# A change to a kernel

A Trainium2 kernel in Tile for eight cores. Each change is traced through the code before it is run; then its result is given, and at the end why.

## The inputs

From the reference program:

~~~python
D_MODEL = 1024
BATCH = 1
SEQ = 1024
DEPTH = 1
GRID_W = 64
N_MEM = 256
BRANCH_W = 256
N_BRANCH = 5
NA_HEADS = 4
NA_HD = 64
NA_KH = 8
NA_KW = 16
DA_HEADS = 4
DA_QK = 32
DA_V = 64
Q_BLOCK = 128
ALIBI_BASE = 8.0
POOL_WINDOWS = (2, 4, 8, 16)
POOL_GROUPS = 4
POOL_GC = 64
SG_CHUNK = 128
SG_GROUPS = 4
SG_GC = 64
MEM_HEADS = 4
MEM_HD = 64
N_SLABS = 15
SLAB_COLS = N_SLABS * BRANCH_W
IN_COLS = SLAB_COLS + N_BRANCH * D_MODEL
EPS = 1e-6
kernel_name = "gated_parallel_hybrid_encoder"
_first_inputs = setup_float32
_narrow_inputs = setup_float32
~~~

The reference program's inputs, by name, type and shape, before any split over the cores:

~~~text
x: bfloat16 [1, 1024, 1024]
mem: bfloat16 [1, 256, 1024]
norm_g: bfloat16 [1, 1024]
w_in: bfloat16 [1, 1024, 8960]
b_gate: bfloat16 [1, 5, 1024]
a_qn_g: bfloat16 [1, 64]
a_kn_g: bfloat16 [1, 64]
a_rpb: bfloat16 [1, 4, 15, 31]
b_qn_g: bfloat16 [1, 32]
b_kn_g: bfloat16 [1, 32]
b_lam_q1: bfloat16 [1, 32]
b_lam_k1: bfloat16 [1, 32]
b_lam_q2: bfloat16 [1, 32]
b_lam_k2: bfloat16 [1, 32]
b_sub_g: bfloat16 [1, 64]
c_w: bfloat16 [1, 4, 64, 64]
c_scale: bfloat16 [1, 256]
d_ln_g: bfloat16 [1, 256]
d_ln_b: bfloat16 [1, 256]
d_ws: bfloat16 [1, 4, 128, 128]
d_bs: bfloat16 [1, 4, 128]
m_norm_g: bfloat16 [1, 1024]
m_wkv: bfloat16 [1, 1024, 512]
m_qn_g: bfloat16 [1, 64]
m_kn_g: bfloat16 [1, 64]
w_branch: bfloat16 [1, 5, 256, 1024]
w_out: bfloat16 [1, 1024, 1024]
~~~

## The kernel

This version passes the check below. Parts that the changes do not touch are left out, as marked.

~~~python
import numpy as np
import concourse.bass as bass
from concourse import mybir
from concourse.libnrt import get_dma_mask_from_physical
from concourse.replica_groups import CoreAddress, logical_to_physical_core_id
BF = mybir.dt.bfloat16
F32 = mybir.dt.float32
FH = mybir.dt.float16
A = mybir.AluOpType
AF = mybir.ActivationFunctionType
X = mybir.AxisListType.X
EPS = 1e-6
NEG = -1e30
PAD = 8
U0 = 896
ALIAS = {"wout": "xt", "MK": "xt", "tg": "wS", "acc": "mt", "wBd": "memT", "pmT": "wkv"}
SIZE = {"xt": 8192, "wS": 6144, "mt": 2048, "memT": 2048, "wkv": 1024}
def input_shard_spec():
    return {}
def _tables():
    mask = np.full((2, 128, 4, 12, 64), NEG, np.float32)
    for half in range(2):
# ... lines 23 to 48 left out
def kernel(tc, ins, outs):
# ... lines 50 to 57 left out
    scratch = nc.dram_tensor("rpb_pad", [24, 160], BF)
    def rv(eng, expr, lo, hi):
        return nc.s_assert_within(eng.snap(expr), lo, hi, skip_runtime_bounds_check_because="partition id is below 8")
    sp, act, pool_e = nc.sync, nc.scalar, nc.gpsimd
    p_sp = sp.partition_id()
# ... lines 63 to 65 left out
    pe_half = rv(nc.tensor, pe_c & 1, 0, 1)
# ... lines 67 to 74 left out
    EN = mybir.EngineType
    with ExitStack() as es:
        es.enter_context(tc.manual_schedule(engines={EN.PE, EN.Activation, EN.DVE, EN.Pool, EN.SP}))
        cp = es.enter_context(tc.sbuf_pool(name="cp", bufs=1))
        wk = es.enter_context(tc.sbuf_pool(name="wk", bufs=2))
        pp = es.enter_context(tc.psum_pool(name="pp", bufs=1))
        def psum(tag, shape, dt=F32, bufs=1):
            return pp.tile(shape, dt, name=tag, tag=tag, bufs=bufs)
        def mm():
            return psum("mm", [128, 512], F32, 2)
        def mmt(dt):
            return psum("mm", [128, 1024], dt, 2)
        def ss():
            return psum("s", [128, 1024], F32, 2)
        def tps():
            return psum("tp", [128, 1024], BF, 1)
        shared = {}
        def const(name, shape, dt):
            tag = ALIAS.get(name, name)
            if tag in SIZE:
                t = shared.setdefault(tag, None) or cp.tile([128, SIZE[tag]], BF, name=tag, tag=tag)
                shared[tag] = t
                n = int(np.prod(shape[1:])) * (2 if dt == F32 else 1)
                f = t[:, 0:n]
                f = f if dt == BF else f.bitcast(dt)
                if len(shape) == 3:
                    f = f.rearrange("p (a b) -> p a b", a=shape[1])
                if len(shape) == 4:
                    f = f.rearrange("p (a b c) -> p a b c", a=shape[1], b=shape[2])
                if len(shape) == 5:
                    f = f.rearrange("p (a b c d) -> p a b c d", a=shape[1], b=shape[2], c=shape[3])
                return f
            return cp.tile(shape, dt, name=name, tag=tag)
# ... lines 108 to 113 left out
        epsc = const("epsc", [128, 1], F32)
# ... lines 115 to 118 left out
        ht = const("ht", [128, 8, 1024 + 2 * PAD], FH)
        NB = const("NB", [128, 4, 12, 64], BF)
        U = const("U", [128, U0 + 1024], F32)
# ... lines 122 to 127 left out
        sp.dma_start(out=xt[:, 0], in_=xv[:, 0])
        act.dma_start(out=gcol[:, 0], in_=ins["norm_g"][0].rearrange("(a p) -> p a", p=128))
        sp.dma_start(out=xt[:, 1], in_=xv[:, 1])
# ... lines 131 to 134 left out
        ident_b, blk_b, blk64_b, flip_b = (mats[:, i, :] for i in range(4))
        ident_ht = const("ident_h", [128, 128], FH)
        ident_h = ident_ht[:]
        wv = w2[:, 0:3840].rearrange("(a p) (s c) -> p a s c", p=128, c=256)
        def col(eng, src, p0, n, j):
            eng.dma_start(out=cols[p0:p0 + n, j:j + 1], in_=src.rearrange("(p o) -> p o", o=1))
        def load_pair(j, s0, step):
            for i in range(2):
                sp.dma_start(out=wS[:, :, j, i], in_=wv[:, :, s0 + step * i, bass.ds(sp_h * 64, 64)])
        def wpair(k, j):
            return wS[:, k, j].rearrange("p a b -> p (a b)")
        load_pair(1, 1, 4)
        load_pair(0, 0, 4)
        sp.dma_start(out=scratch[bass.ds(4 + 4 * sp_half, 15), 48:79], in_=ins["a_rpb"][0][bass.ds(sp_h, 1)].rearrange("o a b -> (o a) b"))
        sp.dma_start(out=slp[:], in_=t_slope[bass.ds(p_sp, 1), 0].partition_broadcast(128))
        load_pair(2, 2, 4)
        pool_e.iota(U[:], pattern=[[-1, U0 + 1024]], base=U0, channel_multiplier=1, allow_small_or_imprecise_dtypes=True)
        pool_e.memset(ht[:, :, 0:PAD], 0.0)
        pool_e.memset(ht[:, :, 1024 + PAD:], 0.0)
        colf = const("colf", [128, 8], F32)
        ssx = const("ssx", [128, 10], F32)
        rx = const("rx", [128, 10], F32)
        gx = const("gx", [128, 8, 128], BF)
        junk = wk.tile([128, 1024], BF, name="junk", tag="junk", bufs=1)
        kT = const("kT", [128, 1024], FH)
        qT = const("qT", [128, 512], FH)
        v = const("v", [128, 8, 128], BF)
        def row_sq(src, j):
            act.activation(junk[:], src, AF.Square, accum_out=ssx[:, j:j + 1])
            nc.vector.tensor_scalar(ssx[:, j:j + 1], ssx[:, j:j + 1], 1.0 / 1024, EPS, A.mult, A.add)
            pool_e.tensor_tensor(rx[:, j:j + 1], ssx[:, j:j + 1], nhalf[:, 0:1], A.pow)
        def row_scale(src, j):
            nc.vector.tensor_scalar(src.bitcast(FH), src, rx[:, j:j + 1], None, A.mult)
        def x_scale(n):
            row_scale(xt[:, n], n)
            tp = mmt(FH) if n % 3 else psum("tp", [128, 1024], FH, 1)
            tp = tp[:].rearrange("p (k q) -> p k q", k=8)
            for k in range(8):
                nc.tensor.transpose(tp[:, k], xt[:, n, 128 * k:128 * k + 128].bitcast(FH), ident_h)
            return tp
        def kproj(t, ks_):
            for k in ks_:
                nc.tensor.matmul(kp[:, 512 * t:512 * t + 512], lhsT=wpair(k, 1), rhs=ht[:, k, PAD + 512 * t:PAD + 512 * t + 512], start=k == 0, stop=k == 7)
        def vproj(t):
            ps = mm()
            for i in range(4):
                for k in range(8):
                    nc.tensor.matmul(ps[:, 128 * i:128 * i + 128], lhsT=ht[:, k, PAD + 128 * (4 * t + i):PAD + 128 * (4 * t + i) + 128], rhs=wpair(k, 2), start=k == 0, stop=k == 7)
            yield
            nc.vector.tensor_copy(v[:, 4 * t:4 * t + 4].rearrange("p a b -> p (a b)"), ps[:])
        def sq_of(ps, n, lo=0, hi=128):
            sq = wk.tile([128, 512], BF, name="sq", tag="sq")
            act.activation(sq[lo:hi, :n], ps, AF.Square)
            return sq
        small = [(ins["a_kn_g"], 0, 64, 1), (ins["b_kn_g"], 64, 32, 1), (ins["b_kn_g"], 96, 32, 1),
                 (ins["a_qn_g"], 0, 64, 0), (ins["b_qn_g"], 64, 32, 0), (ins["b_qn_g"], 96, 32, 0)]
        kp = ss()
        tps_ = {}
        nc.vector.tensor_copy(gx[:], gcol[:, 0].unsqueeze(2).broadcast_to([128, 8, 128]))
        nc.vector.tensor_copy(ident_ht[:], mats[:, 0])
        for n in range(10):
            if n < 8:
# ... lines 197 to 200 left out
                else:
                    for j, nm in enumerate(("b_lam_q1", "b_lam_k1", "b_lam_q2", "b_lam_k2")):
                        if j // 2 == n - 6:
                            pool_e.dma_start(out=lamb[:, j], in_=ins[nm][0].partition_broadcast(128))
            if 1 <= n <= 8:
                tps_[n - 1] = x_scale(n - 1)
            if n >= 2:
                nc.vector.tensor_tensor(ht[:, :, PAD + 128 * n - 256:PAD + 128 * n - 128], tps_[n - 2], gx[:], A.mult)
            if n == 7:
                kproj(0, range(0, 4))
            if n == 8:
                kproj(0, range(4, 8))
        MK = const("MK", [128, 4, 768], BF)
# ... lines 214 to 217 left out
        bgb = const("bgb", [128, 5], BF)
# ... lines 219 to 223 left out
        bgf = const("bgf", [128, 5], F32)
        wBab = const("wBab", [128, 4, 1024], BF)
        wBcm = const("wBcm", [128, 4, 1024], BF)
        xo = const("xo", [128, 2, 512], BF)
# ... lines 228 to 231 left out
        sp.dma_start(out=MK[:], in_=t_mask[bass.ds(sp_half, 1)].rearrange("o p (t f) -> (o p) t f", t=4))
        load_pair(4, 8, 5)
        sp.dma_start(out=gcol[:, 1], in_=ins["m_norm_g"][0].rearrange("(a p) -> p a", p=128))
        sp.dma_start(out=mt[:], in_=ins["mem"][0].rearrange("(a p) d -> p a d", p=128))
# ... lines 236 to 242 left out
        sp.dma_start(out=bgb[:], in_=ins["b_gate"][0].rearrange("i (s n) -> s n i", n=128)[bass.ds(p_sp, 1)].rearrange("o n i -> (o n) i"))
# ... lines 244 to 246 left out
        xov = x2.rearrange("(half pc r j) n -> pc half j r n", half=2, pc=2, r=8)
        GSET = ((2, 4, 3), (0, 1))
        def load_g(i):
            sp.dma_start(out=wG[:, :, i], in_=gv[:, :, i, bass.ds(p_sp * 128, 128)])
        load_g(2)
        sp.dma_start(out=invt[:], in_=t_inv[bass.ds(p_sp, 1)].rearrange("o f -> (o f)").partition_broadcast(64))
        load_g(4)
        sp.dma_start(out=cwb[:], in_=ins["c_w"][0][bass.ds(sp_h, 1)].rearrange("o c e -> (o c) e"))
        sp.dma_start(out=cols[0:64, 5:6], in_=ins["c_scale"][0].rearrange("(h p) -> h p", p=64)[bass.ds(sp_h, 1)].rearrange("o p -> p o"))
# ... lines 256 to 260 left out
        sp.dma_start(out=wsb[:], in_=ins["d_ws"][0].rearrange("g p s -> p g s"))
        sp.dma_start(out=lng[:, 0], in_=ins["d_ln_g"][0].partition_broadcast(128))
        sp.dma_start(out=lng[:, 1], in_=ins["d_ln_b"][0].partition_broadcast(128))
        sp.dma_start(out=bsb[:], in_=ins["d_bs"][0].rearrange("g p -> p g"))
        for tile_, lo, br in ((wBcm, 0, 2), (wBcm, 64, 4), (wBab, 0, 0), (wBab, 64, 1)):
            sp.dma_start(out=tile_[lo:lo + 64], in_=wbv[br].rearrange("(h p) n -> p h n", p=64))
        own = PAD + pe_half * 512
        act.activation(U[:], U[:], AF.Abs, scale=slp[:, 0:1])
        ks = ss()
        def kss(t):
            sq = sq_of(kp[:, 512 * t:512 * t + 512], 512)
            nc.tensor.matmul(ks[:, 512 * t:512 * t + 512], lhsT=blk_b, rhs=sq[:], start=True, stop=True)
        nc.vector.tensor_copy(colf[:, 0:2], cols[:, 0:2])
        nc.vector.tensor_scalar(colf[0:64, 0:1], colf[0:64, 0:1], 0.125, None, A.mult)
        nc.vector.tensor_scalar(colf[64:128, 0:1], colf[64:128, 0:1], 32 ** -0.5, None, A.mult)
        qp = psum("o", [128, 512], F32, 1)
        kproj(1, range(8))
        kss(0)
        for k in range(8):
            nc.tensor.matmul(qp[:], lhsT=wpair(k, 0), rhs=ht[:, k, bass.ds(own, 512)], start=k == 0, stop=k == 7)
        kss(1)
        rk = wk.tile([128, 1024], F32, name="sb", tag="sb")
        rq = wk.tile([128, 1024], F32, name="sb", tag="sb")
        sq = sq_of(qp[:], 512)
        v0 = vproj(0)
        next(v0)
        act.activation(rk[:], ks[:], AF.Ln, bias=epsc[:, 0:1])
        qs = psum("tp", [128, 512], F32, 1)
        nc.tensor.matmul(qs[:], lhsT=blk_b, rhs=sq[:], start=True, stop=True)
        act.activation(rq[:, :512], qs[:], AF.Ln, bias=epsc[:, 0:1])
        act.activation(rk[:], rk[:], AF.Exp, scale=-0.5)
        act.activation(rq[:, :512], rq[:, :512], AF.Exp, scale=-0.5)
        for _ in v0:
            pass
        for t in range(2):
            sl = slice(512 * t, 512 * t + 512)
            nc.vector.scalar_tensor_tensor(kT[:, sl], kp[:, sl], colf[:, 1:2], rk[:, sl], A.mult, A.mult)
        nc.vector.scalar_tensor_tensor(qT[:], qp[:], colf[:, 0:1], rq[:, :512], A.mult, A.mult)
        lm = const("lm", [128, 8], F32)
        lj = const("lj", [128, 32], F32)
        def lam_ops():
            for j in range(2):
                nc.vector.tensor_tensor_reduce(lj[:], lamb[:, 2 * j], lamb[:, 2 * j + 1], 1.0, 0.0, A.mult, A.add, lm[:, j:j + 1])
            act.activation(lm[:, 2:4], lm[:, 0:2], AF.Exp)
            nc.vector.tensor_tensor(lm[:, 4:5], lm[:, 3:4], lm[:, 2:3], A.subtract)
            nc.vector.tensor_scalar(lm[:, 4:5], lm[:, 4:5], 0.2, None, A.subtract)
        yab = [const(f"yab{i}", [128, 256], BF) for i in range(2)]
# ... lines 308 to 318 left out
        cc = es.enter_context(tc.collective(replica_groups=[list(range(8))], shared_outs=dsts, sems=11))
        def a2a(sem, dst, src):
            cc.remote_dma_broadcast_einops(dst, src, remote_sem=cc.sems[sem], rearrange="R p S f -> S p R f")
            cc.wait_inc(cc.sems[sem], 16, acquire=[dst])
        def send(sem, dst, src):
            a2a(sem, dst[:], src[:].rearrange("p (s j) -> p s j", s=8))
        htp = [ht[:, k, PAD:PAD + 1024].rearrange("p (f c q) -> p c f q", f=2, c=2) for k in range(8)]
        gz = {}
        def zgate(pair, name):
            ps = mm()
            for k in range(8):
                nc.tensor.matmul(ps[:], lhsT=wpair(k, pair), rhs=ht[:, k, bass.ds(own, 512)], start=k == 0, stop=k == 7)
            yield
            th = wk.tile([128, 528], F32, name="th", tag="f512", bufs=3)
            act.activation(th[:, :512], ps[:], AF.Tanh, scale=0.5)
            gz[name] = const(name, [128, 512], BF)
            nc.vector.scalar_tensor_tensor(gz[name][:], th[:, :512], 1.0, ps[:], A.add, A.mult)
        def gates(st, pc):
            buf = tg[2 * st + pc].rearrange("p s (i f j) -> p i f s j", f=2, j=32)
            for n, i in enumerate(GSET[st]):
                ps = mm()
                for k in range(8):
                    nc.tensor.matmul(ps[:].rearrange("p (f q) -> p f q", f=2), lhsT=wG[:, k, i], rhs=htp[k][:, pc], start=k == 0, stop=k == 7)
                yield
                act.activation(buf[:, n], ps[:].rearrange("p (f s j) -> p f s j", f=2, s=8), AF.Tanh, bias=bgf[:, i:i + 1], scale=0.5)
            a2a(5 + 2 * st + pc, g_all[2 * st + pc][:], tg[2 * st + pc])
        def gview(i, pc):
            st = 0 if i in GSET[0] else 1
            n = GSET[st].index(i)
            return g_all[2 * st + pc][:, :, 64 * n:64 * n + 64]
        mqT = const("mqT", [128, 512], FH)
        cxs = const("cxs", [64, 528], F32)
        cs = const("cs", [64, 530], F32)
        ones = const("ones", [64, 528], BF)
        memT = const("memT", [128, 8, 256], FH)
        mkT = const("mkT", [128, 256], FH)
        mks_ = const("mks_", [128, 256], F32)
        mv = const("mv", [128, 2, 64], BF)
        side = {}
        def cxmq():
            nc.vector.tensor_copy(gx[:], gcol[:, 1].unsqueeze(2).broadcast_to([128, 8, 128]))
            side["mqs"] = mqs = wk.tile([128, 528], F32, name="mqs", tag="f512", bufs=3)
            for g in range(2):
                ps = mm()
                for k in range(8):
                    nc.tensor.matmul(ps[:, 0:264], lhsT=wpair(k, 4), rhs=ht[:, k, bass.ds(pe_half * 512 + 264 * g, 264)], start=k == 0, stop=k == 7)
                row_sq(mt[:, g], 8 + g)
                yield
                act.activation(cxs[:, 264 * g:264 * g + 264], ps[0:64, 0:264], AF.Copy)
                nc.vector.tensor_copy(mqs[64:128, 264 * g:264 * g + 264], ps[64:128, 0:264])
                row_scale(mt[:, g], 8 + g)
        def memkv():
            nc.vector.tensor_copy(colf[:, 2:5], cols[:, 2:5])
            nc.vector.tensor_scalar(colf[64:128, 2:3], colf[64:128, 2:3], 0.125, None, A.mult)
            nc.vector.tensor_scalar(colf[64:128, 4:5], colf[64:128, 4:5], 0.8, None, A.mult)
            mqs = side["mqs"]
            for i in range(2):
                tp = mmt(FH)[:].rearrange("p (k q) -> p k q", k=8)
                for k in range(8):
                    nc.tensor.transpose(tp[:, k], mt[:, i, 128 * k:128 * k + 128].bitcast(FH), ident_h)
                yield
                nc.vector.tensor_tensor(memT[:, :, 128 * i:128 * i + 128], tp, gx[:], A.mult)
            mkp = mm()
# ... lines 382 to 389 left out
            rq = wk.tile([128, 528], F32, name="rq", tag="f512", bufs=3)
# ... lines 391 to 399 left out
            rk = wk.tile([128, 528], F32, name="rk", tag="f512", bufs=3)
# ... lines 401 to 406 left out
        def mattn():
            pm = wk.tile([128, 1024], BF, name="junk", tag="junk", bufs=1)
# ... lines 409 to 418 left out
            for t in range(4):
                nc.vector.tensor_scalar(pm[:, 256 * t:256 * t + 256], pm[:, 256 * t:256 * t + 256], mst[:, 2, t:t + 1], None, A.mult)
            yield
            pmT = const("pmT", [128, 2, 512], BF)
            tp = mmt(BF)
            tpv = tp[:].rearrange("p (j q) -> p j q", j=2)
            for t in range(4):
                for j in range(2):
# ... lines 427 to 434 left out
            for c in range(2):
                sl = slice(256 * c, 256 * c + 256)
                nc.vector.tensor_tensor(ycm[c][64:128], o[64:128, sl], gz["cm"][64:128, sl], A.mult)
        def cbranch_a():
            nc.vector.tensor_copy(colf[:, 5:6], cols[:, 5:6])
            nc.vector.tensor_scalar(bgf[:], bgb[:], 0.5, None, A.mult)
            nc.vector.tensor_tensor_scan(cs[:, 1:529], ones[:], cxs[:], 0.0, A.mult, A.add)
            dl = wk.tile([64, 512], F32, name="dl", tag="f512", bufs=3)
            nc.vector.tensor_tensor(dl[:], cs[:, bass.ds(dv_w2 + PAD, 512)], cs[:, bass.ds(PAD - dv_w2, 512)], A.subtract)
            pool_e.tensor_tensor(dl[:], dl[:], invt[:], A.mult)
            side["dlb"] = dlb = const("dlb", [64, 512], BF)
            pool_e.tensor_tensor(dlb[:], dl[:], cxs[:, 8:520], A.subtract)
            return iter(())
        def cbranch_b():
            ps = mm()
            nc.tensor.matmul(ps[0:64, :], lhsT=cwb[:], rhs=side["dlb"][:], start=True, stop=True)
            yield
            for c in range(2):
                sl = slice(256 * c, 256 * c + 256)
                nc.vector.scalar_tensor_tensor(ycm[c][0:64], ps[0:64, sl], colf[0:64, 5:6], gz["cm"][0:64, sl], A.mult, A.mult)
            for pc in range(2):
                send(1 + pc, ycm_all[pc], ycm[pc])
        def dbranch():
            wsT = const("wsT", [128, 4, 128], BF)
            tp = mmt(BF)
            for g in range(4):
                nc.tensor.transpose(tp[:, 128 * g:128 * g + 128], wsb[:, g], ident_b)
            uvp = mm()
            for k in range(8):
                nc.tensor.matmul(uvp[:], lhsT=ht[:, k, bass.ds(PAD + pe_c * 128, 128)], rhs=wD[:, k, 0:512], start=k == 0, stop=k == 7)
            yield
            nc.vector.tensor_copy(wsT[:].rearrange("p a b -> p (a b)"), tp[:, 0:512])
            uvz = mm()
            for k in range(8):
                nc.tensor.matmul(uvz[:, 0:256], lhsT=ht[:, k, bass.ds(PAD + pe_c * 128, 128)], rhs=wD[:, k, 512:768], start=k == 0, stop=k == 7)
            duv = const("duv", [128, 512], F32)
            act.activation(duv[:], uvp[:], AF.Gelu_apprx_tanh)
            du, dv = duv[:, 0:256], duv[:, 256:512]
            yield
            dz = const("dz", [128, 256], F32)
            act.activation(dz[:], uvz[:, 0:256], AF.Tanh, scale=0.5)
# ... lines 476 to 497 left out
            yd = const("yd", [128, 256], BF)
            nc.vector.tensor_tensor(yd[:], du, dz[:], A.mult)
            yield
            tp = mmt(BF)
            for j in range(2):
                nc.tensor.transpose(tp[:, 128 * j:128 * j + 128], yd[:, 128 * j:128 * j + 128], ident_b)
            yield
            for rep in range(2):
                nc.vector.tensor_copy(yd8[:, 4 * rep:4 * rep + 4].rearrange("p s (a j) -> p a s j", a=2), tp[:, 0:256].rearrange("p (a s j) -> p a s j", a=2, s=4))
            a2a(0, yd_all[:], yd8[:])
        acc_ = const("acc", [128, 2, 8, 64], F32)
        wBd = const("wBd", [128, 2, 1024], BF)
        wout = const("wout", [128, 8, 1024], BF)
        def nv(t):
            return t[:].rearrange("p (n q) -> p n q", n=8)
        def f512(name):
            return wk.tile([128, 8, 64], F32, name=name, tag="f512", bufs=3)
        def pair_mm(pa, pb, w, yv):
            for n in range(8):
                for h in range(4):
                    for p_, lo in ((pa, 0), (pb, 64)):
                        nc.tensor.matmul(p_[:, 64 * n:64 * n + 64], lhsT=w[lo:lo + 64, h, 128 * n:128 * n + 128], rhs=yv[lo:lo + 64, h], start=h == 0, stop=h == 3)
        def cm_branches(pc):
            acc = acc_[:, pc]
            pc_, pm_ = mm(), mm()
            pair_mm(pc_, pm_, wBcm, ycm_all[pc][:].rearrange("p (h f) j -> p h f j", f=2))
            yield
            nc.vector.scalar_tensor_tensor(acc, gview(2, pc), 1.0, nv(pc_), A.add, A.mult)
            tm = f512("tm")
            nc.vector.scalar_tensor_tensor(tm[:], gview(4, pc), 1.0, nv(pm_), A.add, A.mult)
            pool_e.tensor_tensor(acc, acc, tm[:], A.add)
        def d_branch_mm(pc):
            acc = acc_[:, pc]
            pd_ = mm()
            ydv = yd_all[:].rearrange("p (f c b) (a j) -> p b c f a j", f=2, c=2, a=2)
            for n in range(8):
                for j in range(2):
                    rhs = ydv[:, bass.ds(pe_par, 1), pc, :, j].rearrange("p o f j -> p (o f) j")
                    nc.tensor.matmul(pd_[:, 64 * n:64 * n + 64].rearrange("p (f j) -> p f j", f=2), lhsT=wBd[:, j, 128 * n:128 * n + 128], rhs=rhs, start=j == 0, stop=j == 1)
            yield
            tm = f512("tm")
            nc.vector.scalar_tensor_tensor(tm[:], gview(3, pc), 1.0, nv(pd_), A.add, A.mult)
            pool_e.tensor_tensor(acc, acc, tm[:], A.add)
        mg = [const(f"mg{i}", [128, 8, 64], BF) for i in range(2)]
        def tail(pc):
            pa, pb = mm(), mm()
            pair_mm(pa, pb, wBab, yab_all[pc][:].rearrange("p (h f) j -> p h f j", f=2))
            yield
            t1, t2 = f512("t1"), f512("t2")
            for n in range(0, 8, 4):
                sl = slice(n, n + 4)
                for tt, gi, p_ in ((t1, 0, pa), (t2, 1, pb)):
                    nc.vector.scalar_tensor_tensor(tt[:, sl], gview(gi, pc)[:, sl], 1.0, p_[:, 64 * n:64 * n + 256].rearrange("p (n q) -> p n q", n=4), A.add, A.mult)
                nc.vector.tensor_tensor(t1[:, sl], t1[:, sl], acc_[:, pc, sl], A.add)
                nc.vector.tensor_tensor(mg[pc][:, sl], t1[:, sl], t2[:, sl], A.add)
            yield
            ps = mm()
            for k in range(8):
                for nh in range(2):
                    nc.tensor.matmul(ps[64 * nh:64 * nh + 64, :], lhsT=mg[pc][:, k], rhs=wout[:, k, 512 * nh:512 * nh + 512], start=k == 0, stop=k == 7)
            yield
# ... lines 559 to 573 left out
        SPAN = ((0, 5), (0, 6), (0, 6), (1, 6))
        nst = const("nst", [128, 4, 4], F32)
        dst = const("dst", [128, 4, 16], F32)
        osb = [const(f"osb{t}", [128, 128], BF) for t in range(4)]
        S, P, PT, O = {}, {}, {}, {}
        def p_tile():
            return wk.tile([128, 1024], BF, name="P", tag="P", bufs=4)
        def n_scores(t):
            j0, j1 = SPAN[t]
            n = 128 * (j1 - j0)
            s = S["n", t] = ss()
            nbv = NB[:, t].rearrange("p a b -> p (a b)")
            for a0 in range(0, n, 512):
                a1 = min(n, a0 + 512)
                nc.tensor.matmul(s[:, a0:a1], lhsT=flip_b, rhs=nbv[:, 128 * j0 + a0:128 * j0 + a1], start=True, stop=False)
                if t == 0:
                    nc.tensor.matmul(s[:, a0:a1], lhsT=flip_b, rhs=MK[:, t, 128 * j0 + a0:128 * j0 + a1], start=False, stop=False)
                nc.tensor.matmul(s[:, a0:a1], lhsT=qT[0:64, 128 * t:128 * t + 128], rhs=kT[0:64, bass.ds(pe_half * 256 + 128 * j0 + a0, a1 - a0)], start=False, stop=True)
        def n_soft(t):
            n = 128 * (SPAN[t][1] - SPAN[t][0])
            s = S["n", t]
            nc.vector.tensor_reduce(nst[:, t, 1:2], s[:, :n], X, A.max, negate=True)
            p = P["n", t] = p_tile()
            act.activation(p[:, :n], s[:, :n], AF.Exp, bias=nst[:, t, 1:2], accum_out=nst[:, t, 2:3])
        def n_tr(t):
            n = 128 * (SPAN[t][1] - SPAN[t][0])
            tp = tps()
            for j in range(n // 128):
                nc.tensor.transpose(tp[:, 128 * j:128 * j + 128], P["n", t][:, 128 * j:128 * j + 128], ident_b)
            pT = PT["n", t] = wk.tile([128, 1024], BF, name="pT", tag="pT")
            act.activation(pT[:, :n], tp[:, :n], AF.Copy)
        def n_pv(t):
            j0, j1 = SPAN[t]
            o = psum("o", [128, 64], F32, 1)
            for j in range(j0, j1):
                nc.tensor.matmul(o[:], lhsT=PT["n", t][:, 128 * (j - j0):128 * (j - j0) + 128], rhs=v[:, bass.ds(pe_half * 2 + j, 1), 0:64].rearrange("p o e -> p (o e)"), start=j == j0, stop=j == j1 - 1)
            nc.vector.reciprocal(nst[:, t, 3:4], nst[:, t, 2:3])
            nc.vector.tensor_scalar(osb[t][:, 0:64], o[:], nst[:, t, 3:4], None, A.mult)
        def d_scores(t, m):
            s = S[m, t] = ss()
            lo = 64 + 32 * m
            for a in range(2):
                nc.tensor.matmul(s[:, 512 * a:512 * a + 512], lhsT=qT[lo:lo + 32, 128 * t:128 * t + 128], rhs=kT[lo:lo + 32, 512 * a:512 * a + 512], start=True, stop=True, tile_position=(lo, 0))
        off0 = U0 - dv_half * 512
        def d_soft(t, m):
            st = dst[:, t]
            sb = wk.tile([128, 1024], F32, name="sb", tag="sb")
            nc.vector.tensor_tensor_reduce(sb[:], S[m, t][:], U[:, bass.ds(off0 - 128 * t, 1024)], 1.0, -3e38, A.subtract, A.max, st[:, m:m + 1])
            nc.vector.tensor_scalar(st[:, 2 + m:3 + m], st[:, m:m + 1], -1.0, None, A.mult)
            p = P[m, t] = p_tile()
            act.activation(p[:], sb[:], AF.Exp, bias=st[:, 2 + m:3 + m], accum_out=st[:, 4 + m:5 + m])
        def d_mix(t):
            st = dst[:, t]
            nc.vector.reciprocal(st[:, 6:8], st[:, 4:6])
            nc.vector.scalar_tensor_tensor(st[:, 8:9], st[:, 4:5], lm[:, 4:5], st[:, 7:8], A.mult, A.mult)
            nc.vector.tensor_scalar(P[1, t][:], P[1, t][:], st[:, 8:9], None, A.mult)
            nc.vector.tensor_tensor(P[0, t][:], P[0, t][:], P[1, t][:], A.add)
        def d_tr(t):
            tp = tps()
            for j in range(8):
                nc.tensor.transpose(tp[:, 128 * j:128 * j + 128], P[0, t][:, 128 * j:128 * j + 128], ident_b)
            pT = PT["d", t] = wk.tile([128, 1024], BF, name="pT", tag="pT")
            act.activation(pT[:], tp[:], AF.Copy)
        def d_pv(t):
            st = dst[:, t]
            o = psum("o", [128, 64], F32, 1)
            for j in range(8):
                nc.tensor.matmul(o[:], lhsT=PT["d", t][:, 128 * j:128 * j + 128], rhs=v[:, j, 64:128], start=j == 0, stop=j == 7)
            ob = O[t] = wk.tile([128, 64], F32, name="ob", tag="ob")
            oj = wk.tile([128, 64], F32, name="oj", tag="oj")
            nc.vector.tensor_scalar(ob[:], o[:], st[:, 6:7], None, A.mult)
            nc.vector.tensor_tensor_reduce(oj[:], ob[:], ob[:], 1.0, 0.0, A.mult, A.add, st[:, 9:10])
            nc.vector.tensor_scalar(st[:, 9:10], st[:, 9:10], 1.0 / 64, EPS, A.mult, A.add)
            pool_e.tensor_tensor(st[:, 10:11], st[:, 9:10], nhalf[:, 0:1], A.pow)
        def ab_out(t):
            nc.vector.tensor_scalar(osb[t][:, 64:128], O[t][:], dst[:, t, 10:11], None, A.mult)
            tp = tps()
            nc.tensor.transpose(tp[:, 0:128], osb[t][:], ident_b)
            pc, q = t // 2, t % 2
            nc.vector.scalar_tensor_tensor(yab[pc][:, 128 * q:128 * q + 128], tp[:, 0:128], colf[:, 4:5], gz["ab"][:, 128 * t:128 * t + 128], A.mult, A.mult)
            if q == 1:
                send(3 + pc, yab_all[pc], yab[pc])
        def late_loads():
            sp.dma_start(out=wBd[:], in_=wbv[3].rearrange("(h p) n -> p h n", p=128))
            sp.dma_start(out=wout[:], in_=ins["w_out"][0].rearrange("(a p) n -> p a n", p=128))
            for pc in range(2):
                for nh in range(2):
                    for hf in range(2):
                        src = xov[pc, hf, :, bass.ds(p_sp, 1), 512 * nh:512 * nh + 512].rearrange("j o n -> j (o n)")
                        sp.dma_start(out=xo[64 * nh + 32 * hf:64 * nh + 32 * hf + 32, pc], in_=src)
            return iter(())
        fill = [vproj(1), cxmq(), memkv(), zgate(3, "ab"), zgate(5, "cm"), cbranch_a, late_loads, mattn(), cbranch_b(),
                gates(0, 0), gates(1, 0), gates(0, 1), dbranch(), gates(1, 1), cm_branches(0), d_branch_mm(0), tail(0), cm_branches(1), d_branch_mm(1)]
        def pump(n=1):
            while fill and n:
                g = fill[0]
                if callable(g):
                    g = fill[0] = g()
                try:
                    next(g)
                    n -= 1
                except StopIteration:
                    fill.pop(0)
        n_scores(0)
        d_scores(0, 1)
        pool_e.memset(ones[:], 1.0)
        pool_e.memset(cs[:, 0:1], 0.0)
        pump()
        for t in range(5):
            if t < 4:
                n_soft(t)
                if t == 0:
                    lam_ops()
                    for j in range(1, 4):
                        nbt = NB[:, j].rearrange("p b c -> p (b c)")
                        pool_e.tensor_tensor(nbt, nbt, MK[:, j], A.add)
            if t:
                d_mix(t - 1)
            if 1 < t:
                ab_out(t - 2)
            pump()
            if t < 4:
                d_scores(t, 0)
            if t:
                d_tr(t - 1)
            if t < 4:
                d_soft(t, 1)
            pump()
            if t < 4:
                n_tr(t)
                d_soft(t, 0)
            if t:
                d_pv(t - 1)
            pump()
            if t < 4:
                n_pv(t)
            if t < 3:
                n_scores(t + 1)
                d_scores(t + 1, 1)
            pump()
        ab_out(3)
        pump(100)
        for _ in tail(1):
            pass
~~~

## The check

Each version is built for the chip and then run in the instruction-level simulator with its race detector on. The run must end, and the outputs must be finite and agree with the reference within bounds. A version can fail by a data race, a semaphore race, a deadlock, NaN or inf, wrong values, a read of memory that it has not written, or a refusal by the build. The simulator fills memory that was never written with NaN and refuses most reads of bytes that still belong to an earlier tile. Tile gives a tile its slot at its first write; tiles of one tag take their slots in the order in which the code first writes them, while other ready work may be reordered; a deadlock over slots is found when the kernel is built.

## Change 1, to the kernel above

~~~diff
--- before.py
+++ after.py
@@ -80,10 +80,8 @@
         pp = es.enter_context(tc.psum_pool(name="pp", bufs=1))
         def psum(tag, shape, dt=F32, bufs=1):
             return pp.tile(shape, dt, name=tag, tag=tag, bufs=bufs)
-        def mm():
-            return psum("mm", [128, 512], F32, 2)
-        def mmt(dt):
-            return psum("mm", [128, 1024], dt, 2)
+        def mm(tag="mn", dt=F32):
+            return psum(tag, [128, 512 if dt == F32 else 1024], dt, 1)
         def ss():
             return psum("s", [128, 1024], F32, 2)
         def tps():
@@ -148,6 +146,13 @@
         sp.dma_start(out=scratch[bass.ds(4 + 4 * sp_half, 15), 48:79], in_=ins["a_rpb"][0][bass.ds(sp_h, 1)].rearrange("o a b -> (o a) b"))
         sp.dma_start(out=slp[:], in_=t_slope[bass.ds(p_sp, 1), 0].partition_broadcast(128))
         load_pair(2, 2, 4)
+        ones = const("ones", [64, 528], BF)
+        nc.vector.memset(ones[:], 1.0)
+        wrm = psum("o", [128, 512], F32, 1)
+        def warm(n):
+            for _ in range(n):
+                nc.tensor.matmul(wrm[:], lhsT=ones[:, 0:128], rhs=ones[:, bass.ds(pe_half * 8, 512)], start=True, stop=True)
+        warm(11)
         pool_e.iota(U[:], pattern=[[-1, U0 + 1024]], base=U0, channel_multiplier=1, allow_small_or_imprecise_dtypes=True)
         pool_e.memset(ht[:, :, 0:PAD], 0.0)
         pool_e.memset(ht[:, :, 1024 + PAD:], 0.0)
@@ -167,16 +172,16 @@
             nc.vector.tensor_scalar(src.bitcast(FH), src, rx[:, j:j + 1], None, A.mult)
         def x_scale(n):
             row_scale(xt[:, n], n)
-            tp = mmt(FH) if n % 3 else psum("tp", [128, 1024], FH, 1)
+            tp = mm(("tp", "mm", "mn")[n % 3], FH)
             tp = tp[:].rearrange("p (k q) -> p k q", k=8)
             for k in range(8):
                 nc.tensor.transpose(tp[:, k], xt[:, n, 128 * k:128 * k + 128].bitcast(FH), ident_h)
             return tp
         def kproj(t, ks_):
             for k in ks_:
-                nc.tensor.matmul(kp[:, 512 * t:512 * t + 512], lhsT=wpair(k, 1), rhs=ht[:, k, PAD + 512 * t:PAD + 512 * t + 512], start=k == 0, stop=k == 7)
+                nc.tensor.matmul((kp0, kp1)[t][:], lhsT=wpair(k, 1), rhs=ht[:, k, PAD + 512 * t:PAD + 512 * t + 512], start=k == 0, stop=k == 7)
         def vproj(t):
-            ps = mm()
+            ps = mm(("mm", "mn")[t])
             for i in range(4):
                 for k in range(8):
                     nc.tensor.matmul(ps[:, 128 * i:128 * i + 128], lhsT=ht[:, k, PAD + 128 * (4 * t + i):PAD + 128 * (4 * t + i) + 128], rhs=wpair(k, 2), start=k == 0, stop=k == 7)
@@ -188,7 +193,7 @@
             return sq
         small = [(ins["a_kn_g"], 0, 64, 1), (ins["b_kn_g"], 64, 32, 1), (ins["b_kn_g"], 96, 32, 1),
                  (ins["a_qn_g"], 0, 64, 0), (ins["b_qn_g"], 64, 32, 0), (ins["b_qn_g"], 96, 32, 0)]
-        kp = ss()
+        kp0, kp1 = (psum("s", [128, 512], F32, 2) for _ in range(2))
         tps_ = {}
         nc.vector.tensor_copy(gx[:], gcol[:, 0].unsqueeze(2).broadcast_to([128, 8, 128]))
         nc.vector.tensor_copy(ident_ht[:], mats[:, 0])
@@ -203,6 +208,7 @@
                         if j // 2 == n - 6:
                             pool_e.dma_start(out=lamb[:, j], in_=ins[nm][0].partition_broadcast(128))
             if 1 <= n <= 8:
+                warm(2 if n < 6 else 0)
                 tps_[n - 1] = x_scale(n - 1)
             if n >= 2:
                 nc.vector.tensor_tensor(ht[:, :, PAD + 128 * n - 256:PAD + 128 * n - 128], tps_[n - 2], gx[:], A.mult)
@@ -266,36 +272,29 @@
             sp.dma_start(out=tile_[lo:lo + 64], in_=wbv[br].rearrange("(h p) n -> p h n", p=64))
         own = PAD + pe_half * 512
         act.activation(U[:], U[:], AF.Abs, scale=slp[:, 0:1])
-        ks = ss()
-        def kss(t):
-            sq = sq_of(kp[:, 512 * t:512 * t + 512], 512)
-            nc.tensor.matmul(ks[:, 512 * t:512 * t + 512], lhsT=blk_b, rhs=sq[:], start=True, stop=True)
         nc.vector.tensor_copy(colf[:, 0:2], cols[:, 0:2])
         nc.vector.tensor_scalar(colf[0:64, 0:1], colf[0:64, 0:1], 0.125, None, A.mult)
         nc.vector.tensor_scalar(colf[64:128, 0:1], colf[64:128, 0:1], 32 ** -0.5, None, A.mult)
+        def norm(ps, out, c):
+            sq = sq_of(ps, 512)
+            m = mm("tp")
+            nc.tensor.matmul(m[:], lhsT=blk_b, rhs=sq[:], start=True, stop=True)
+            r = wk.tile([128, 1024], F32, name="sb", tag="sb")
+            act.activation(r[:, :512], m[:], AF.Ln, bias=epsc[:, 0:1])
+            act.activation(r[:, :512], r[:, :512], AF.Exp, scale=-0.5)
+            nc.vector.scalar_tensor_tensor(out, ps, colf[:, c:c + 1], r[:, :512], A.mult, A.mult)
         qp = psum("o", [128, 512], F32, 1)
-        kproj(1, range(8))
-        kss(0)
         for k in range(8):
             nc.tensor.matmul(qp[:], lhsT=wpair(k, 0), rhs=ht[:, k, bass.ds(own, 512)], start=k == 0, stop=k == 7)
-        kss(1)
-        rk = wk.tile([128, 1024], F32, name="sb", tag="sb")
-        rq = wk.tile([128, 1024], F32, name="sb", tag="sb")
-        sq = sq_of(qp[:], 512)
-        v0 = vproj(0)
-        next(v0)
-        act.activation(rk[:], ks[:], AF.Ln, bias=epsc[:, 0:1])
-        qs = psum("tp", [128, 512], F32, 1)
-        nc.tensor.matmul(qs[:], lhsT=blk_b, rhs=sq[:], start=True, stop=True)
-        act.activation(rq[:, :512], qs[:], AF.Ln, bias=epsc[:, 0:1])
-        act.activation(rk[:], rk[:], AF.Exp, scale=-0.5)
-        act.activation(rq[:, :512], rq[:, :512], AF.Exp, scale=-0.5)
-        for _ in v0:
-            pass
-        for t in range(2):
-            sl = slice(512 * t, 512 * t + 512)
-            nc.vector.scalar_tensor_tensor(kT[:, sl], kp[:, sl], colf[:, 1:2], rk[:, sl], A.mult, A.mult)
-        nc.vector.scalar_tensor_tensor(qT[:], qp[:], colf[:, 0:1], rq[:, :512], A.mult, A.mult)
+        norm(kp0[:], kT[:, 0:512], 1)
+        kproj(1, range(8))
+        norm(qp[:], qT[:], 0)
+        vp = [vproj(0), vproj(1)]
+        next(vp[0])
+        norm(kp1[:], kT[:, 512:1024], 1)
+        next(vp[1])
+        for v_ in vp:
+            next(v_, None)
         lm = const("lm", [128, 8], F32)
         lj = const("lj", [128, 32], F32)
         def lam_ops():
@@ -325,7 +324,7 @@
         htp = [ht[:, k, PAD:PAD + 1024].rearrange("p (f c q) -> p c f q", f=2, c=2) for k in range(8)]
         gz = {}
         def zgate(pair, name):
-            ps = mm()
+            ps = mm("mm")
             for k in range(8):
                 nc.tensor.matmul(ps[:], lhsT=wpair(k, pair), rhs=ht[:, k, bass.ds(own, 512)], start=k == 0, stop=k == 7)
             yield
@@ -335,8 +334,10 @@
             nc.vector.scalar_tensor_tensor(gz[name][:], th[:, :512], 1.0, ps[:], A.add, A.mult)
         def gates(st, pc):
             buf = tg[2 * st + pc].rearrange("p s (i f j) -> p i f s j", f=2, j=32)
+            if (st, pc) == (0, 0):
+                nc.vector.tensor_scalar(bgf[:], bgb[:], 0.5, None, A.mult)
             for n, i in enumerate(GSET[st]):
-                ps = mm()
+                ps = mm("mm")
                 for k in range(8):
                     nc.tensor.matmul(ps[:].rearrange("p (f q) -> p f q", f=2), lhsT=wG[:, k, i], rhs=htp[k][:, pc], start=k == 0, stop=k == 7)
                 yield
@@ -349,7 +350,6 @@
         mqT = const("mqT", [128, 512], FH)
         cxs = const("cxs", [64, 528], F32)
         cs = const("cs", [64, 530], F32)
-        ones = const("ones", [64, 528], BF)
         memT = const("memT", [128, 8, 256], FH)
         mkT = const("mkT", [128, 256], FH)
         mks_ = const("mks_", [128, 256], F32)
@@ -373,7 +373,7 @@
             nc.vector.tensor_scalar(colf[64:128, 4:5], colf[64:128, 4:5], 0.8, None, A.mult)
             mqs = side["mqs"]
             for i in range(2):
-                tp = mmt(FH)[:].rearrange("p (k q) -> p k q", k=8)
+                tp = mm(dt=FH)[:].rearrange("p (k q) -> p k q", k=8)
                 for k in range(8):
                     nc.tensor.transpose(tp[:, k], mt[:, i, 128 * k:128 * k + 128].bitcast(FH), ident_h)
                 yield
@@ -420,7 +420,7 @@
                 nc.vector.tensor_scalar(pm[:, 256 * t:256 * t + 256], pm[:, 256 * t:256 * t + 256], mst[:, 2, t:t + 1], None, A.mult)
             yield
             pmT = const("pmT", [128, 2, 512], BF)
-            tp = mmt(BF)
+            tp = mm(dt=BF)
             tpv = tp[:].rearrange("p (j q) -> p j q", j=2)
             for t in range(4):
                 for j in range(2):
@@ -437,7 +437,6 @@
                 nc.vector.tensor_tensor(ycm[c][64:128], o[64:128, sl], gz["cm"][64:128, sl], A.mult)
         def cbranch_a():
             nc.vector.tensor_copy(colf[:, 5:6], cols[:, 5:6])
-            nc.vector.tensor_scalar(bgf[:], bgb[:], 0.5, None, A.mult)
             nc.vector.tensor_tensor_scan(cs[:, 1:529], ones[:], cxs[:], 0.0, A.mult, A.add)
             dl = wk.tile([64, 512], F32, name="dl", tag="f512", bufs=3)
             nc.vector.tensor_tensor(dl[:], cs[:, bass.ds(dv_w2 + PAD, 512)], cs[:, bass.ds(PAD - dv_w2, 512)], A.subtract)
@@ -456,19 +455,20 @@
                 send(1 + pc, ycm_all[pc], ycm[pc])
         def dbranch():
             wsT = const("wsT", [128, 4, 128], BF)
-            tp = mmt(BF)
+            tp = mm(dt=BF)
             for g in range(4):
                 nc.tensor.transpose(tp[:, 128 * g:128 * g + 128], wsb[:, g], ident_b)
+            yield
+            nc.vector.tensor_copy(wsT[:].rearrange("p a b -> p (a b)"), tp[:, 0:512])
             uvp = mm()
             for k in range(8):
                 nc.tensor.matmul(uvp[:], lhsT=ht[:, k, bass.ds(PAD + pe_c * 128, 128)], rhs=wD[:, k, 0:512], start=k == 0, stop=k == 7)
             yield
-            nc.vector.tensor_copy(wsT[:].rearrange("p a b -> p (a b)"), tp[:, 0:512])
+            duv = const("duv", [128, 512], F32)
+            act.activation(duv[:], uvp[:], AF.Gelu_apprx_tanh)
             uvz = mm()
             for k in range(8):
                 nc.tensor.matmul(uvz[:, 0:256], lhsT=ht[:, k, bass.ds(PAD + pe_c * 128, 128)], rhs=wD[:, k, 512:768], start=k == 0, stop=k == 7)
-            duv = const("duv", [128, 512], F32)
-            act.activation(duv[:], uvp[:], AF.Gelu_apprx_tanh)
             du, dv = duv[:, 0:256], duv[:, 256:512]
             yield
             dz = const("dz", [128, 256], F32)
@@ -498,7 +498,7 @@
             yd = const("yd", [128, 256], BF)
             nc.vector.tensor_tensor(yd[:], du, dz[:], A.mult)
             yield
-            tp = mmt(BF)
+            tp = mm(dt=BF)
             for j in range(2):
                 nc.tensor.transpose(tp[:, 128 * j:128 * j + 128], yd[:, 128 * j:128 * j + 128], ident_b)
             yield
@@ -509,7 +509,7 @@
         wBd = const("wBd", [128, 2, 1024], BF)
         wout = const("wout", [128, 8, 1024], BF)
         def nv(t):
-            return t[:].rearrange("p (n q) -> p n q", n=8)
+            return t.rearrange("p (n q) -> p n q", n=8)
         def f512(name):
             return wk.tile([128, 8, 64], F32, name=name, tag="f512", bufs=3)
         def pair_mm(pa, pb, w, yv):
@@ -519,7 +519,8 @@
                         nc.tensor.matmul(p_[:, 64 * n:64 * n + 64], lhsT=w[lo:lo + 64, h, 128 * n:128 * n + 128], rhs=yv[lo:lo + 64, h], start=h == 0, stop=h == 3)
         def cm_branches(pc):
             acc = acc_[:, pc]
-            pc_, pm_ = mm(), mm()
+            s_ = ss()
+            pc_, pm_ = s_[:, 0:512], s_[:, 512:1024]
             pair_mm(pc_, pm_, wBcm, ycm_all[pc][:].rearrange("p (h f) j -> p h f j", f=2))
             yield
             nc.vector.scalar_tensor_tensor(acc, gview(2, pc), 1.0, nv(pc_), A.add, A.mult)
@@ -528,7 +529,7 @@
             pool_e.tensor_tensor(acc, acc, tm[:], A.add)
         def d_branch_mm(pc):
             acc = acc_[:, pc]
-            pd_ = mm()
+            pd_ = psum("s", [128, 512], F32, 2)
             ydv = yd_all[:].rearrange("p (f c b) (a j) -> p b c f a j", f=2, c=2, a=2)
             for n in range(8):
                 for j in range(2):
@@ -536,11 +537,12 @@
                     nc.tensor.matmul(pd_[:, 64 * n:64 * n + 64].rearrange("p (f j) -> p f j", f=2), lhsT=wBd[:, j, 128 * n:128 * n + 128], rhs=rhs, start=j == 0, stop=j == 1)
             yield
             tm = f512("tm")
-            nc.vector.scalar_tensor_tensor(tm[:], gview(3, pc), 1.0, nv(pd_), A.add, A.mult)
+            nc.vector.scalar_tensor_tensor(tm[:], gview(3, pc), 1.0, nv(pd_[:]), A.add, A.mult)
             pool_e.tensor_tensor(acc, acc, tm[:], A.add)
         mg = [const(f"mg{i}", [128, 8, 64], BF) for i in range(2)]
         def tail(pc):
-            pa, pb = mm(), mm()
+            s_ = ss()
+            pa, pb = s_[:, 0:512], s_[:, 512:1024]
             pair_mm(pa, pb, wBab, yab_all[pc][:].rearrange("p (h f) j -> p h f j", f=2))
             yield
             t1, t2 = f512("t1"), f512("t2")
@@ -551,7 +553,7 @@
                 nc.vector.tensor_tensor(t1[:, sl], t1[:, sl], acc_[:, pc, sl], A.add)
                 nc.vector.tensor_tensor(mg[pc][:, sl], t1[:, sl], t2[:, sl], A.add)
             yield
-            ps = mm()
+            ps = psum("s", [128, 512], F32, 2)
             for k in range(8):
                 for nh in range(2):
                     nc.tensor.matmul(ps[64 * nh:64 * nh + 64, :], lhsT=mg[pc][:, k], rhs=wout[:, k, 512 * nh:512 * nh + 512], start=k == 0, stop=k == 7)
@@ -604,11 +606,12 @@
             act.activation(pT[:, :n], tp[:, :n], AF.Copy)
         def n_pv(t):
             j0, j1 = SPAN[t]
-            o = psum("o", [128, 64], F32, 1)
+            o = O["p", t][:, 0:64]
             for j in range(j0, j1):
-                nc.tensor.matmul(o[:], lhsT=PT["n", t][:, 128 * (j - j0):128 * (j - j0) + 128], rhs=v[:, bass.ds(pe_half * 2 + j, 1), 0:64].rearrange("p o e -> p (o e)"), start=j == j0, stop=j == j1 - 1)
+                nc.tensor.matmul(o, lhsT=PT["n", t][:, 128 * (j - j0):128 * (j - j0) + 128], rhs=v[:, bass.ds(pe_half * 2 + j, 1), 0:64].rearrange("p o e -> p (o e)"), start=j == j0, stop=j == j1 - 1)
+        def n_out(t):
             nc.vector.reciprocal(nst[:, t, 3:4], nst[:, t, 2:3])
-            nc.vector.tensor_scalar(osb[t][:, 0:64], o[:], nst[:, t, 3:4], None, A.mult)
+            nc.vector.tensor_scalar(osb[t][:, 0:64], O["p", t][:, 0:64], nst[:, t, 3:4], None, A.mult)
         def d_scores(t, m):
             s = S[m, t] = ss()
             lo = 64 + 32 * m
@@ -635,83 +638,106 @@
             pT = PT["d", t] = wk.tile([128, 1024], BF, name="pT", tag="pT")
             act.activation(pT[:], tp[:], AF.Copy)
         def d_pv(t):
+            o = O["p", t + 1][:, 64:128]
+            for j in range(8):
+                nc.tensor.matmul(o, lhsT=PT["d", t][:, 128 * j:128 * j + 128], rhs=v[:, j, 64:128], start=j == 0, stop=j == 7)
+        def d_out(t):
             st = dst[:, t]
-            o = psum("o", [128, 64], F32, 1)
-            for j in range(8):
-                nc.tensor.matmul(o[:], lhsT=PT["d", t][:, 128 * j:128 * j + 128], rhs=v[:, j, 64:128], start=j == 0, stop=j == 7)
             ob = O[t] = wk.tile([128, 64], F32, name="ob", tag="ob")
             oj = wk.tile([128, 64], F32, name="oj", tag="oj")
-            nc.vector.tensor_scalar(ob[:], o[:], st[:, 6:7], None, A.mult)
+            nc.vector.tensor_scalar(ob[:], O["p", t + 1][:, 64:128], st[:, 6:7], None, A.mult)
             nc.vector.tensor_tensor_reduce(oj[:], ob[:], ob[:], 1.0, 0.0, A.mult, A.add, st[:, 9:10])
             nc.vector.tensor_scalar(st[:, 9:10], st[:, 9:10], 1.0 / 64, EPS, A.mult, A.add)
             pool_e.tensor_tensor(st[:, 10:11], st[:, 9:10], nhalf[:, 0:1], A.pow)
+        def ab_tr(t):
+            nc.vector.tensor_scalar(osb[t][:, 64:128], O[t][:], dst[:, t, 10:11], None, A.mult)
+            tp = O["t", t] = tps()
+            nc.tensor.transpose(tp[:, 0:128], osb[t][:], ident_b)
         def ab_out(t):
-            nc.vector.tensor_scalar(osb[t][:, 64:128], O[t][:], dst[:, t, 10:11], None, A.mult)
-            tp = tps()
-            nc.tensor.transpose(tp[:, 0:128], osb[t][:], ident_b)
             pc, q = t // 2, t % 2
-            nc.vector.scalar_tensor_tensor(yab[pc][:, 128 * q:128 * q + 128], tp[:, 0:128], colf[:, 4:5], gz["ab"][:, 128 * t:128 * t + 128], A.mult, A.mult)
+            nc.vector.scalar_tensor_tensor(yab[pc][:, 128 * q:128 * q + 128], O["t", t][:, 0:128], colf[:, 4:5], gz["ab"][:, 128 * t:128 * t + 128], A.mult, A.mult)
             if q == 1:
                 send(3 + pc, yab_all[pc], yab[pc])
-        def late_loads():
+        def load_wBd():
             sp.dma_start(out=wBd[:], in_=wbv[3].rearrange("(h p) n -> p h n", p=128))
-            sp.dma_start(out=wout[:], in_=ins["w_out"][0].rearrange("(a p) n -> p a n", p=128))
-            for pc in range(2):
-                for nh in range(2):
-                    for hf in range(2):
-                        src = xov[pc, hf, :, bass.ds(p_sp, 1), 512 * nh:512 * nh + 512].rearrange("j o n -> j (o n)")
-                        sp.dma_start(out=xo[64 * nh + 32 * hf:64 * nh + 32 * hf + 32, pc], in_=src)
             return iter(())
-        fill = [vproj(1), cxmq(), memkv(), zgate(3, "ab"), zgate(5, "cm"), cbranch_a, late_loads, mattn(), cbranch_b(),
-                gates(0, 0), gates(1, 0), gates(0, 1), dbranch(), gates(1, 1), cm_branches(0), d_branch_mm(0), tail(0), cm_branches(1), d_branch_mm(1)]
-        def pump(n=1):
-            while fill and n:
-                g = fill[0]
-                if callable(g):
-                    g = fill[0] = g()
-                try:
-                    next(g)
-                    n -= 1
-                except StopIteration:
-                    fill.pop(0)
+        streams = {
+            "g": [zgate(3, "ab"), zgate(5, "cm"), gates(0, 0), gates(1, 0), gates(0, 1), gates(1, 1)],
+            "m": [cxmq(), memkv(), load_wBd, cbranch_a, mattn(), cbranch_b()],
+            "d": [dbranch()],
+            "f": [cm_branches(0), d_branch_mm(0), tail(0), cm_branches(1), d_branch_mm(1)],
+        }
+        def pump(names):
+            for c in names:
+                q = streams[c]
+                while q:
+                    if callable(q[0]):
+                        q[0] = q[0]()
+                    if next(q[0], 1) is None:
+                        break
+                    q.pop(0)
         n_scores(0)
         d_scores(0, 1)
-        pool_e.memset(ones[:], 1.0)
         pool_e.memset(cs[:, 0:1], 0.0)
-        pump()
-        for t in range(5):
-            if t < 4:
-                n_soft(t)
-                if t == 0:
-                    lam_ops()
-                    for j in range(1, 4):
-                        nbt = NB[:, j].rearrange("p b c -> p (b c)")
-                        pool_e.tensor_tensor(nbt, nbt, MK[:, j], A.add)
-            if t:
+        PLAN = (("m", "m", ""), ("gm", "gm", "g"), ("gm", "gm", "g"), ("gm", "gm", "g"))
+        for t in range(4):
+            n_soft(t)
+            if t == 0:
+                lam_ops()
+                for j in range(1, 4):
+                    nbt = NB[:, j].rearrange("p b c -> p (b c)")
+                    pool_e.tensor_tensor(nbt, nbt, MK[:, j], A.add)
+                sp.dma_start(out=wout[:], in_=ins["w_out"][0].rearrange("(a p) n -> p a n", p=128))
+                for pc in range(2):
+                    for nh in range(2):
+                        for hf in range(2):
+                            src = xov[pc, hf, :, bass.ds(p_sp, 1), 512 * nh:512 * nh + 512].rearrange("j o n -> j (o n)")
+                            sp.dma_start(out=xo[64 * nh + 32 * hf:64 * nh + 32 * hf + 32, pc], in_=src)
+            else:
                 d_mix(t - 1)
-            if 1 < t:
-                ab_out(t - 2)
-            pump()
-            if t < 4:
-                d_scores(t, 0)
+                n_out(t - 1)
+            if t > 1:
+                d_out(t - 2)
+            pump(PLAN[t][0])
+            d_scores(t, 0)
             if t:
                 d_tr(t - 1)
-            if t < 4:
-                d_soft(t, 1)
-            pump()
-            if t < 4:
-                n_tr(t)
-                d_soft(t, 0)
+            d_soft(t, 1)
+            pump(PLAN[t][1])
+            n_tr(t)
+            if t < 3:
+                n_scores(t + 1)
+            d_soft(t, 0)
+            if t > 1:
+                ab_tr(t - 2)
+            pump(PLAN[t][2])
+            if t > 1:
+                ab_out(t - 2)
+            O["p", t] = psum("o", [128, 128], F32, 1)
             if t:
                 d_pv(t - 1)
-            pump()
-            if t < 4:
-                n_pv(t)
             if t < 3:
-                n_scores(t + 1)
                 d_scores(t + 1, 1)
-            pump()
+            n_pv(t)
+        d_mix(3)
+        n_out(3)
+        d_out(2)
+        pump("g")
+        d_tr(3)
+        pump("m")
+        ab_tr(2)
+        pump("g")
+        ab_out(2)
+        O["p", 4] = psum("o", [128, 128], F32, 1)
+        d_pv(3)
+        d_out(3)
+        pump("gm")
+        ab_tr(3)
+        pump("d")
         ab_out(3)
-        pump(100)
+        for _ in range(20):
+            pump("gmd")
+        for _ in range(20):
+            pump("f")
         for _ in tail(1):
             pass
~~~

### Trace

1. Hunks in order.
 - `mm(tag="mn", dt)` with bufs 1 replaces `mm()`/`mmt()`, which had two slots of "mm".
 - `ones` and its memset move up, on VectorE now. `wrm` takes "o"; `warm` matmuls are added.
 - `x_scale` rotates over tp, mm, mn. `kproj` writes `kp0`/`kp1`, tag "s". `vproj(t)` uses mm or mn.
 - `norm` replaces `kss`, `ks`, `rk`, `rq`.
 - `zgate` and `gates` use "mm"; the `bgf` scaling moves into `gates(0, 0)`.
 - `memkv`, `mattn` and `dbranch` use "mn"; `dbranch` is reordered.
 - `cm_branches`, `d_branch_mm` and `tail` use "s".
 - PV products share one "o" tile, with separate `n_out`/`d_out`; `ab_out` is split.
 - `late_loads` is split; four streams replace `fill`; the loop is reordered.

2. Banks. "s" is 2 slots × 4 KiB = 4 banks; "mm", "mn", "o" and "tp" take one each. The total is 8 of 8. An FH or BF tile is 1024 × 2 B = 2 KiB, one bank. "mm" formerly had 2, so the sum is unchanged.

3. Does `warm` read defined bytes? `nc.vector.memset(ones[:], 1.0)` comes first. The last column is 8 + 512 = 520 of 528, K = 64, M = 128, output 512 fp32. `wrm` is never read, and its last write is at n = 5 (`2 if n < 6 else 0`). `qp`, the next "o" tile, is written later on the same engine. The later scan still reads `ones` as [64, 528].

4. `x_scale` slots: x 0 takes tp, 1 mm, 2 mn, 3 tp. At loop n, PE fills tile n-1, then VectorE empties n-2. Tile 3 (n = 4) needs tile 0, emptied at n = 2. Tile 7 (n = 8) takes mm from tile 4, emptied at n = 6. `kproj(0, ...)` at n = 7 reads tokens 0..511, written at n = 2..5.

5. `norm`. kp0 and kp1 take the two "s" slots. `norm(kp0)` puts its sum in tp (x 6 was emptied at n = 8), runs Ln and Exp on ScalarE, then the product, which has one PSUM input (`ps`) and `r` in SBUF. `colf[:, 0:2]` is written before it. `kproj(1)` fills kp1; `norm(qp)` and `norm(kp1)` reuse tp after each Ln. "sq" and "sb" have two slots and each tile dies within its norm. `vproj(0)` in mm and `vproj(1)` in mn are each resumed once by `next(v_, None)`, so all of `v` is written. kT is complete in both halves.

6. "s" in the loop. Before t = 0: n(0), d(0,1). At t: `n_soft(t)` frees n(t), and `d_scores(t, 0)` takes that slot. `d_soft(t, 1)` frees the other, and the moved `n_scores(t + 1)` takes it. `d_soft(t, 0)` frees its slot and `d_scores(t + 1, 1)` takes it. At t = 3 nothing new is scored. Each take is emitted after its release.

7. "o". t = 0: `n_pv(0)` writes columns 0:64. t = 1: `n_out(0)` reads them, then the new tile gets `d_pv(0)` in 64:128 and `n_pv(1)` in 0:64. t = 2: `n_out(1)` and `d_out(0)`, through `O["p", t + 1]`, read tile 1. After the loop, `n_out(3)` and `d_out(2)` read tile 3, and tile 4 holds `d_pv(3)` for `d_out(3)`. Does the second `start` in the bank harm the first sum? The Trainium skill's PSUM page says `first_mm` clears bits and leaves data; the d group is complete by then, so the sum survives.

8. "tp": `ab_tr(t-2)` holds it until `ab_out(t-2)`. Between stands only `pump("g")` (mm), or at the end `pump("d")`, whose printed lines use mn. `d_tr` and `n_tr` are emptied by their own ScalarE copies. "ob" has 2 slots and lives from `d_out` to `ab_tr`. "pT" and "P" keep their former holders: at most 3 of 4 P tiles are live when `n_soft(t)` asks.

9. Overlays by `ALIAS`. `wout` covers MK in xt: MK is read by `n_scores(0)` and the Pool adds, both emitted before the moved wout DMA. tg covers wS: `cxmq` issues its last wS reads at t = 0, zgate ab at t = 1 first pump, zgate cm at the second. `gates(0, 0)` first writes tg when resumed at t = 2. `load_wBd` follows `memkv` in stream m, so memT is dead. pmT follows the wkv reads. acc is written only in stream f, after mt.

10. Names and values. `bgf` is scaled in the first segment of the first gates generator, before any bias read. `gz["ab"]` exists from t = 1 and is first read by `ab_out(0)` at t = 2. `gz["cm"]` is set at t = 1, third pump; `mattn` ends later. `colf[:, 4:5]` is set at t = 1, first pump. `cs[:, 0:1]` is memset before the loop. Stream g has 12 yields in all and gets 12 pumps before the drain; twenty more rounds cover the rest.

11. "f512" has three slots: mqs (t = 0), th ab, th cm at t = 1, then rq and rk after the th tiles are consumed. mqs can stay live throughout: with rq and rk it makes three.

12. Can streams m and d lock over the single mn slot? `pump("d")` comes after ten m pumps; printed yields in m are 6, hidden ones unknown, so m may still be suspended with mn held. Then dbranch's transposes wait on PE for m's evacuation, which is emitted later on VectorE or ScalarE. A cycle needs that evacuation to sit behind something requiring later PE work. In pump N, PE runs G, M, D, while the other engines run the evacuations of pump N-1 in the same order. M_N waits for D_{N-1}'s evacuation, which needs only PE work already past; D_N waits for M_N's in the next pump, preceded only by G_N's, whose matmuls stand before D_N. No cycle arises, provided a matmul and its evacuation are separated by a yield. The printed pieces obey this: dbranch tp/uvp/uvz, memkv tp and cxmq.

13. Does any generator hold two mn tiles? dbranch now copies tp before uvp and runs Gelu before uvz. `cxmq` evacuates before its second `mm()`. The hidden parts of `memkv` (mkp onward), `mattn` and `dbranch` cannot be checked; a pair of live tiles there could deadlock. `mks_` and `mqs` in SBUF suggest evacuation, but do not prove it.

14. Stream f. `s_` halves are separate banks, so row tiles at 0 and 64 in `pair_mm` never share one. This matters because the skill's PSUM page reports an error for two TensorE writes from different row tiles of one tiling mode into one bank × quadrant. `nv` now takes APs, and callers pass `pc_`, `pm_`, `pd_[:]`. `tail` holds `s_`, then `ps`: two slots. Hidden lines of `tail` are left unjudged.

15. Collectives: every `a2a` keeps its own semaphore index (0, 1-2, 3-4, 5-8), and the order is the same on all cores. No wait is dropped with the removed blocks: `ks`, `rk` and `rq` carried only tracked dependencies.

16. Weighing. No printed line yields a fault. The riskiest new access is the shared single mn slot between m and d, closed as far as visible by the order in step 12 and by dbranch's copy before `uvp = mm()`. A deadlock from unseen lines is the remaining danger. The forecast is a pass.

Verdict before the run: it passes the check (chance of passing: 73 in 100).

### Result

The version passed the check.

## Why change 1 passed

A near version read memory that it had not written, or went out of bounds:

~~~text
concourse.bass_interp.WorkerFailure: Worker process crashed during simulation: 1 (exit code 1), 2 (exit code 1), 3 (exit code 1), 4 (exit code 1), 5 (exit code 1), 6 (exit code 1), 7 (exit code 1), 8 (exit code 1)
Worker 1 raised RuntimeError: Attempt to read data for sbuf tensor bgf_326 (id: 39) accessed memory that's uninitialized
(The other workers' errors are in this exception's `raised`, and on stderr.)
~~~

From that version to this one:

~~~diff
--- before.py
+++ after.py
@@ -335,4 +335,6 @@
         def gates(st, pc):
             buf = tg[2 * st + pc].rearrange("p s (i f j) -> p i f s j", f=2, j=32)
+            if (st, pc) == (0, 0):
+                nc.vector.tensor_scalar(bgf[:], bgb[:], 0.5, None, A.mult)
             for n, i in enumerate(GSET[st]):
                 ps = mm("mm")
@@ -436,5 +438,4 @@
         def cbranch_a():
             nc.vector.tensor_copy(colf[:, 5:6], cols[:, 5:6])
-            nc.vector.tensor_scalar(bgf[:], bgb[:], 0.5, None, A.mult)
             nc.vector.tensor_tensor_scan(cs[:, 1:529], ones[:], cxs[:], 0.0, A.mult, A.add)
             dl = wk.tile([64, 512], F32, name="dl", tag="f512", bufs=3)
~~~

The place that could most easily have broken is the bias `bgf[:, i:i + 1]` of the gate activations. The change replaces one `fill` queue, where `cbranch_a` stood before `gates(0, 0)`, with streams "g" and "m". By hand: "m" is pumped at t = 0 twice (the two yields of `cxmq`) and at t = 1 twice (the two printed transpose yields of `memkv`). So `cbranch_a` has not run when t = 2 begins. Stream "g" reaches `gates(0, 0)` in the third pump of t = 1, up to its first yield. `pump("gm")` at t = 2 serves "g" first, and there `act.activation(buf[:, n], ...)` reads `bgf`.

With the scaling in `cbranch_a`, that read is traced before any write, which gives the near version's message "sbuf tensor bgf_326 ... accessed memory that's uninitialized". The message names the tensor, not the instruction; the activation is the likely reader.

The version that passed puts `nc.vector.tensor_scalar(bgf[:], bgb[:], 0.5, None, A.mult)` in the first segment of `gates(0, 0)`, ahead of its activations. The rule comes from the code and the message: Tile orders a read after a write traced earlier, and a write traced later does not fill it.

On a chip. No chip run of this version is shown, and a pass in the simulator leaves that open.

The trace in hindsight. The forecast was right. Step 10 decided it: `bgf` is "scaled in the first segment of the first gates generator, before any bias read", which is the line whose absence broke the near version. Step 16 nevertheless ranked the shared "mn" slot as riskiest, and no step noted that `cbranch_a` would now come too late.

Step 6 is false in "At t = 3 nothing new is scored": `d_scores(t, 0)` has no guard and scores d(3, 0) at t = 3; only the scores of t + 1 stop. The slot conclusion stands.

Steps 9, 11, 12, 13 and 14 rest partly on left-out lines of `memkv`, `mattn`, `dbranch` and `tail`. The build and run settle their open doubt about a slot deadlock.

To carry over. When one work queue is split into streams that are pumped separately, list each value that one generator writes and another reads, and count the pumps to see that the write is traced before the first read.
